# Encoder layer: gated recurrence, spatial gating, routed experts, per-token embeddings

A Trainium2 kernel in raw Bass, and a series of changes to it. Each change is traced through the code, then its result is given.

The kernel runs 768 tokens, as six tiles of 128, through a mixing stage with a bidirectional gated recurrence and a spatial gating branch, then through sixteen routed experts, an embedding branch and a final norm. Each engine has its own instruction stream, and counting semaphores alone order the streams. Outside the expert rounds, each PSUM result is a numbered group in one of eight banks: `filled` counts finished groups, `act_drained` and `dve_drained` count the drains, and `wait_bank` holds a group until the one eight places earlier is drained. The large weight matrices pass through the six slots of `ring`; `split_high` writes a float32r high part and `split_low` the remainder, so that `product3` forms each product in three passes. Large buffers are shared over time, for example `v_tm` and `gr` in `regN`, and many have an F32 name and an F32R name.

## The inputs

The reference program's inputs, by name, type and shape:

~~~text
x_prompt: float32 [1, 256, 1024]
x_sample: float32 [1, 512, 1024]
p_prompt: float32 [1, 1, 256, 256]
p_sample: float32 [1, 1, 512, 256]
g_mix: float32 [1, 1024]
w_in: float32 [1, 1024, 2048]
conv_w: float32 [1, 4, 512]
conv_b: float32 [1, 512]
lru_w_a: float32 [1, 2, 8, 64, 64]
lru_b_a: float32 [1, 2, 512]
lru_w_x: float32 [1, 2, 8, 64, 64]
lru_b_x: float32 [1, 2, 512]
lru_lambda: float32 [1, 2, 512]
sgu_ln_g: float32 [1, 512]
sgu_ln_b: float32 [1, 512]
sgu_w_s: float32 [1, 8, 128, 128]
sgu_b_s: float32 [1, 8, 128]
g_rec_out: float32 [1, 512]
g_sgu_out: float32 [1, 512]
w_out: float32 [1, 1024, 1024]
g_ffn: float32 [1, 1024]
w_router_group: float32 [1, 1024, 4]
b_router_group: float32 [1, 4]
w_router_expert: float32 [1, 1024, 16]
b_router_expert: float32 [1, 16]
w_exp_gate: float32 [1, 16, 1024, 512]
w_exp_up: float32 [1, 16, 1024, 512]
w_exp_down: float32 [1, 16, 512, 1024]
g_ple: float32 [1, 1024]
w_ple_gate: float32 [1, 1024, 1024]
w_ple_proj: float32 [1, 256, 1024]
g_final: float32 [1024]
~~~

## The kernel

This version passes the check below. Parts that the changes do not touch are left out, as marked.

~~~python
from contextlib import ExitStack
import concourse.bass as bass
from concourse import mybir
F32 = mybir.dt.float32
F32R = mybir.dt.float32r
BF16 = mybir.dt.bfloat16
I32 = mybir.dt.int32
ALU = mybir.AluOpType
ACT = mybir.ActivationFunctionType
AX = mybir.AxisListType
P = 128
D = 1024
KD = D // P
NPROMPT, NSAMPLE = 256, 512
NTOK = NPROMPT + NSAMPLE
NT = NTOK // P
SEGS = [(0, NPROMPT), (NPROMPT, NSAMPLE)]
DR = 512
C4 = DR // P
NH = 8
HD = DR // NH
NG, NEG = 4, 4
NE = NG * NEG
DE = 512
F4 = DE // P
DPLE = 256
EPS = 1e-6
CAP = 160
CAP2 = CAP - P
MAX_OVER = 2 * NTOK // CAP
NROUND = NE + MAX_OVER
NSLOT = NROUND * CAP
CLASSES = (64, 80, 96, 112, 128, 144, 160)
NYG = 8
MASKED = -3.0e38
CONV_W, CONV_B, B_A, B_X, LAM, G_REC, G_SGU, B_S = 0, 16, 20, 28, 36, 44, 48, 52
NPAR = 60
def hybrid_encoder_kernel(nc, x_prompt, x_sample, p_prompt, p_sample, g_mix, w_in, conv_w, conv_b, lru_w_a,
# ... lines 39 to 42 left out
    n2_dram = nc.dram_tensor("n2_scratch", (NTOK, D), F32, kind="Internal").ap()
    y_dram = nc.dram_tensor("y_scratch", (NSLOT, D), F32, kind="Internal").ap()
    def token_rows(prompt, sample, i):
        src, at = (prompt, i) if i < 2 else (sample, i - 2)
        return src[at * P:(at + 1) * P, :]
    with ExitStack() as ctx:
        def sb(name, shape, dt=F32):
            return ctx.enter_context(nc.sbuf_tensor(name, shape, dt))
        def sem(name):
            return ctx.enter_context(nc.semaphore(name))
        big_at = [(nc.sbuf_usable_end - 4 * (6 * 4096 + 3 * NT * D + 5 * NTOK + C4 * NTOK)) // 32 * 32]
        def region(name, shape):
            at = big_at[0]
            big_at[0] += 4 * shape[1] * (shape[2] if len(shape) > 2 else 1)
            return (nc.alloc_sbuf_tensor_at(name, shape, F32, offset=at),
                    nc.alloc_sbuf_tensor_at(name + "_r", shape, F32R, offset=at))
# ... lines 59 to 62 left out
        regR, _ = region("regR", [P, 5 * NTOK])
        regX, regXR = region("regX", [P, C4 * NTOK])
        wsT = sb("wsT", [P, NH, P])
        def slot3(s):
            return ring[:, s, :].rearrange("p (k n) -> p k n", k=KD)
        early = ring[:, 5, :]
        wbd = early[:, 0:2048]
        w_s = early[:, 2048:3072].rearrange("p (h s) -> p h s", h=NH)
        ln_g = early[:, 3072:3584]
        ln_b = early[:, 3584:4096]
        nT = regT[:, :].rearrange("p (k t) -> p k t", k=KD)
        nT_hi = regTR[:, :].rearrange("p (i k t) -> p k i t", i=NT, k=KD)
        nT_lo = hR[:, :, :].rearrange("p i (k t) -> p k i t", k=KD)
        ys_hi = regTR[:, 0:C4 * NTOK].rearrange("p (c t) -> p c t", c=C4)
        ys_lo = regTR[:, C4 * NTOK:2 * C4 * NTOK].rearrange("p (c t) -> p c t", c=C4)
        xc_hi = ringR[:, 2, 0:C4 * NTOK].rearrange("p (c t) -> p c t", c=C4)
        xc_lo = regXR[:, :].rearrange("p (c t) -> p c t", c=C4)
        SPLIT = {"xr": (0, 1), "v": (2, 3), "u": (4, 0), "gr": (1, 2), "wo0": (3, 4), "wo1": (0, 1)}
        n2T_buf = regR[:, 0:2 * D].rearrange("p (b k t) -> p b k t", b=2, k=KD)
        ntok = regN[:, :].rearrange("p (i d) -> p i d", i=NT)
        v_tm = regN[:, 0:NT * DR].rearrange("p (i d) -> p i d", i=NT)
        u_tm = regN[:, NT * DR:2 * NT * DR].rearrange("p (i d) -> p i d", i=NT)
        gr = regN[:, 0:C4 * NTOK].rearrange("p (c t) -> p c t", c=C4)
        TR, TI, A0, TT, HF = (regR[:, j * NTOK:(j + 1) * NTOK] for j in range(5))
        xc = regX[:, :].rearrange("p (c t) -> p c t", c=C4)
        ident = sb("ident", [P, P])
        zeros = sb("zeros", [P, 512])
        ones = sb("ones", [P, 2])
        gB = sb("gB", [P, D])
        par_rows = regR[0:NPAR, 0:P]
        chan = sb("chan", [P, NPAR])
        wr = sb("wr", [P, KD, NG + NE])
        br = sb("br", [P, NG + NE])
        tri = sb("tri", [P, P], BF16)
# ... lines 97 to 111 left out
        def tiny(n):
            at = taken[0]
            taken[0] += n
            assert taken[0] <= 400
            return small[:, at:at + n]
# ... lines 117 to 138 left out
        bank = [ctx.enter_context(nc.psum_tensor(f"bank{b}", [P, 512], F32)) for b in range(8)]
# ... lines 140 to 174 left out
        yg_in = [sem(f"yg_in{b}") for b in range(NYG)]
        p_in = sem("p_in")
        moe_added = sem("moe_added")
        gF_in, pgm_done = sem("gF_in"), sem("pgm_done")
        fin_sumsq, fin_rstd, fin_norm = sem("fin_sumsq"), sem("fin_rstd"), sem("fin_norm")
        stored = sem("stored")
        groups = [(f"nT{i}{j}", "dve") for i in range(NT) for j in range(2)]
        groups += [("par", "dve")]
        groups += [(f"xr{c}{s}", "dve") for c in range(C4) for s in range(2)]
        groups += [(f"wsT{j}", "act") for j in range(2)]
        fillers = [[f"v{2 * j + a}" for a in range(2)] for j in range(3)]
        fillers += [[f"u{2 * j + a}" for a in range(2)] for j in range(3)]
        gates_right = [f"gr{c}{s}" for c in range(C4) for s in range(2)]
        fillers += [[f"mix{hh}" for hh in range(NH)] + gates_right[:4], gates_right[4:]]
        for unit in range(8):
            groups += [(f"gate{unit}{g}{s}", "act") for g in range(2) for s in range(2)]
            groups += [(x, "dve" if x[:3] == "mix" else "act") for x in fillers[unit]]
        groups += [(f"ysT{c}{s}", "dve") for c in range(C4) for s in range(2)]
        first_half = [("s", i) for i in range(4)] + [("ssq", 0)] + [("r", i) for i in range(4)]
        first_half += [(g, i) for i in range(4, NT) for g in "sr"]
        groups += [("ssq" if g == "ssq" else f"out{i}0{g}", "dve") for g, i in first_half]
        pT_groups = [(f"pT{k}{s}", "act" if s else "dve") for k in range(2) for s in range(2)]
        for i in range(NT + 2):
            if i < NT:
                groups += [(f"out{i}1{g}", "dve") for g in "sr"]
            if i == NT:
# ... lines 201 to 211 left out
        NGROUP = len(groups)
# ... lines 213 to 225 left out
        drainer = dict(allgroups)
        def ps(name):
            return bank[number[name] % 8]
        def wait_full(eng, name):
            eng.wait_ge(filled, number[name] + 1)
        def wait_drained(eng, name):
            eng.wait_ge(act_drained if drainer[name] == "act" else dve_drained, drain_count[name])
        def wait_bank(pe, name):
            n = number[name]
            if n >= 8 and not NGROUP <= n < NGROUP + 8:
                wait_drained(pe, allgroups[n - 8][0])
        class Chain:
            def __init__(self, eng, s):
                self.eng, self.sem, self.n = eng, s, 0
            def link(self, ins):
                self.n += 1
                ins.then_inc(self.sem, 1)
                self.eng.wait_ge(self.sem, self.n)
        ssum, rstd = tiny(6 * 3), tiny(6 * 3)
        fsum, frstd = tiny(6), tiny(6)
# ... lines 246 to 253 left out
        def tiny(n):
            at = taken[0] - first
            taken[0] += n
            assert at + n <= 5 * NTOK - 2900
            return regR[:, 2900 + at:2900 + at + n]
# ... lines 259 to 273 left out
        T_NUM, T_EXP, T_COUNT = 0, 1, 16
        def yg(n):
            b = n % NYG
            return ring[:, 4 + b // 4, (b % 4) * D:(b % 4 + 1) * D]
        def moe_slots(par):
            return (1, 2, 3) if par == 0 else (4, 5, 0)
        QW = 1024
        def split_high(act, unit):
            lo, hi = SPLIT[unit]
            act.wait_ge(ring_in[lo], 32 if unit == "wo1" else 16)
            for q in range(4):
                c = slice(q * QW, (q + 1) * QW)
                nc.scalar.activation(ringR[:, hi, c], ring[:, lo, c], ACT.Copy).then_inc(hi_ready[unit], 1)
        def split_low(eng, engine, unit, quarters=range(4)):
            lo, hi = SPLIT[unit]
            for q in quarters:
                c = slice(q * QW, (q + 1) * QW)
                eng.wait_ge(hi_ready[unit], q + 1)
                engine.tensor_tensor(ringR[:, lo, c], ring[:, lo, c], ringR[:, hi, c].bitcast(F32), ALU.subtract).then_inc(lo_ready[unit], 1)
        def both_parts(unit):
            return tuple(ringR[:, s, :].rearrange("p (k n) -> p k n", k=KD) for s in reversed(SPLIT[unit]))
        block = ctx.enter_context(nc.Block())
        @block.sync
        def _(sp):
            for i in range(NT):
                sp.dma_start(h[:, i, :], token_rows(x_prompt, x_sample, i)).then_inc(x_in[i], 16)
                if i == 0:
                    sp.dma_start(gB[:], g_mix[0].partition_broadcast(P)).then_inc(gB_in, 16)
            def load_in(s, col):
                sp.dma_start(slot3(s), w_in[:, col:col + DR].rearrange("(k p) n -> p k n", p=P)).then_inc(ring_in[s], 16)
            rows = lambda w, pat, **kw: w.rearrange(pat, **kw)
# ... lines 305 to 325 left out
            sp.dma_start(br[:, NG:], b_router_expert[0].partition_broadcast(P)).then_inc(wr_in, 16)
            wait_full(sp, f"xr{C4 - 1}1")
            load_in(1, DR)
            sp.wait_ge(consts, 16)
            more_rows = y_dram[NE * CAP:, :]
            whole = MAX_OVER * CAP // P
            for j in range(2):
                cols = slice(j * 512, (j + 1) * 512)
                sp.dma_start(more_rows[0:whole * P, cols].rearrange("(a p) d -> p a d", p=P),
                             zeros[:, :].unsqueeze(1).to_broadcast([P, whole, 512])).then_inc(zeroed, 16)
                sp.dma_start(more_rows[whole * P:, cols], zeros[0:MAX_OVER * CAP - whole * P, :]).then_inc(zeroed, 16)
            sp.wait_ge(v_ready, NT)
            wait_drained(sp, "wsT1")
            for i in range(NT):
                sp.dma_start(p_tm[:, i, :], token_rows(p_prompt, p_sample, i)).then_inc(p_in, 16)
            for j, (s, last) in enumerate(((3, "v5"), (0, "u5"))):
                wait_full(sp, last)
                sp.dma_start(slot3(s), w_out[:, j * 512:(j + 1) * 512].rearrange("(k p) n -> p k n", p=P)).then_inc(ring_in[s], 16)
            wait_full(sp, f"gr{C4 - 1}1")
            for i in range(NT):
                sp.dma_start(h[:, i, :], token_rows(x_prompt, x_sample, i)).then_inc(x_in[i], 16)
            def load_weights(s, src, e, waits):
                for sm, value in waits:
                    sp.wait_ge(sm, value)
                w = src[bass.ds(e, 1), :, :].rearrange("a r n -> (a r) n")
                dst = ring[:, s, :].rearrange("p (k n) -> p k n", k=F4) if src is w_exp_down else slot3(s)
                sp.dma_start(dst, w.rearrange("(k p) n -> p k n", p=P)).then_inc(ring_in[s], 16)
            def load_expert(par, e, waits):
                for s, src, wait in zip(moe_slots(par), (w_exp_gate, w_exp_up, w_exp_down), waits):
                    load_weights(s, src, e, wait)
# ... lines 356 to 389 left out
        def _(pool):
            nc.gpsimd.memset(wbd, 0.0).then_inc(consts, 1)
            nc.gpsimd.memset(zeros[:], 0.0).then_inc(consts, 1)
            nc.gpsimd.memset(ident[:], 0.0).then_inc(consts, 1)
            nc.gpsimd.memset(tri[:], 1.0).then_inc(consts, 1)
            pool.wait_ge(consts, 4)
            nc.gpsimd.affine_select(out=ident[:], in_=ident[:], compare_op=ALU.not_equal, fill=1.0, base=0,
                                    pattern=[[-1, P]], channel_multiplier=1).then_inc(consts, 1)
            nc.gpsimd.affine_select(out=tri[:], in_=tri[:], compare_op=ALU.is_gt, fill=0.0, base=0,
                                    pattern=[[1, P]], channel_multiplier=-1).then_inc(consts, 1)
            nc.gpsimd.memset(ones[:], 1.0).then_inc(consts, 1)
            nc.gpsimd.memset(onesb[:], 1.0).then_inc(consts, 1)
            nc.gpsimd.memset(nhalf, -0.5).then_inc(consts, 1)
            nc.gpsimd.memset(rankm[:, NE:NE + 2, :], -1.0).then_inc(consts, 1)
            nc.gpsimd.iota(iota[:], pattern=[[1, CAP]], base=0, channel_multiplier=0,
                           allow_small_or_imprecise_dtypes=True).then_inc(consts, 1)
# ... lines 406 to 409 left out
            nc.gpsimd.iota(tokid[:, :, 0:1], pattern=[[0, NT], [0, 1]], base=0, channel_multiplier=1,
                           allow_small_or_imprecise_dtypes=True).then_inc(consts, 1)
            nc.gpsimd.iota(tokid[:, :, 1:2], pattern=[[P, NT], [0, 1]], base=0, channel_multiplier=0,
                           allow_small_or_imprecise_dtypes=True).then_inc(consts, 1)
            nc.gpsimd.iota(iota4[:], pattern=[[1, 4]], base=-4, channel_multiplier=0,
                           allow_small_or_imprecise_dtypes=True).then_inc(consts, 1)
            ch = Chain(pool, pool_seq)
            pool.wait_ge(consts, 16)
            def rstd_of(src, dst, n, scale, out_sem):
                ch.link(nc.gpsimd.tensor_scalar(src, src, scale, EPS, ALU.mult, ALU.add))
                nc.gpsimd.tensor_tensor(dst, src, nhalf[:, 0:n], ALU.pow).then_inc(out_sem, 1)
            def norm_rstd(k, tiles=range(NT)):
                for i in tiles:
                    pool.wait_ge(sumsq_done, k * NT + i + 1)
                    a = k * NT + i
                    rstd_of(ssum[:, a:a + 1], rstd[:, a:a + 1], 1, 1.0 / D, rstd_done)
            norm_rstd(0)
            split_low(pool, nc.gpsimd, "xr", (2,))
            split_low(pool, nc.gpsimd, "v")
            split_low(pool, nc.gpsimd, "u")
            for i in range(NT):
                pool.wait_ge(ln_var, i + 1)
                ch.link(nc.gpsimd.tensor_scalar(lvar[:, i:i + 1], mv[:, 2 * i + 1:2 * i + 2], 1.0, EPS, ALU.mult, ALU.add))
                nc.gpsimd.tensor_tensor(lrstd[:, i:i + 1], lvar[:, i:i + 1], nhalf[:, 0:1], ALU.pow).then_inc(ln_rstd, 1)
            split_low(pool, nc.gpsimd, "gr")
            pool.wait_ge(us_sq, NT)
            rstd_of(usum, urstd, NT, 1.0 / DR, us_rstd)
            split_low(pool, nc.gpsimd, "wo0")
            wait_drained(pool, "ssq")
            rstd_of(rsum, rrstd, NT, 1.0 / DR, rr_rstd)
            norm_rstd(1)
            pool.wait_ge(n2_stored, 16 * NT)
            def gather(r, par, ids_at):
                pool.wait_ge(ids_ready, 2 * (ids_at + 1))
                pool.sem_inc(gather_go, 1)
                nc.gpsimd.indirect_dma_start(moe["xg", par], None, n2_dram,
                                             bass.IndirectOffsetOnAxis(ap=idsi[:, par, 0:1], axis=0)).then_inc(gathered[par], 16)
                nc.gpsimd.indirect_dma_start(moe["xg2", par], None, n2_dram,
                                             bass.IndirectOffsetOnAxis(ap=idsi[0:CAP2, par, 1:2], axis=0)).then_inc(gathered[par], 16)
            wait_full(pool, f"route{NT - 1}")
            gather(0, 0, 0)
            gather(1, 1, 1)
            with pool.Fori(1, NE // 2 + 1) as i:
                for par in range(2):
                    r = 2 * i + par
                    pool.wait_ge(t_full, 3 * (r - 1))
                    gather(r, par, r)
            more = pool.value_load(table[0:1, T_NUM:T_NUM + 1], min_val=0, max_val=MAX_OVER)
            with pool.If(more > 0):
                with pool.Fori(0, more) as j:
                    pool.wait_ge(t_full, 3 * (NE + 1 + j))
                    gather(NE + j, 0, NE + 2 + j)
            pool.wait_ge(yhi_full, NE + more)
            pool.wait_ge(thi_full, NE + more)
            pool.wait_ge(y_stored[0], 32 * (NE // 2 + more))
            pool.wait_ge(y_stored[1], 32 * (NE // 2))
            pool.sem_inc(gather_go, 1)
            for i in range(NT):
                for a in range(2):
                    n = 2 * i + a
                    if n >= NYG:
                        pool.wait_ge(moe_added, n - NYG + 1)
                    nc.gpsimd.indirect_dma_start(yg(n), None, y_dram,
                                                 bass.IndirectOffsetOnAxis(ap=slots[:, a, i:i + 1], axis=0)).then_inc(yg_in[n % NYG], 16)
                if i >= NYG // 2 - 1:
                    norm_rstd(2, [i - NYG // 2 + 1])
            for i in range(NT + 1):
                if NT - NYG // 2 + 1 <= i + 2 < NT:
                    norm_rstd(2, [i + 2])
                if i >= 1:
                    pool.wait_ge(fin_sumsq, i)
                    rstd_of(fsum[:, i - 1:i], frstd[:, i - 1:i], 1, 1.0 / D, fin_rstd)
        @block.tensor
        def _(pe):
            pe.wait_ge(consts, 16)
            def transposes(name, parts):
                wait_bank(pe, name)
                at = 0
                for src, n in parts:
                    q = nc.tensor.transpose(ps(name)[:src.shape[1], at:at + n], src, ident[0:n, 0:n])
                    at += n
                q.then_inc(filled, 1)
            def product(name, out, pairs):
                wait_bank(pe, name)
                for k, (a, b) in enumerate(pairs):
                    q = nc.tensor.matmul(out, a, b, start=(k == 0), stop=(k == len(pairs) - 1))
                q.then_inc(filled, 1)
            def product3(name, out, terms):
                wait_bank(pe, name)
                passes = [(a[i], b[j]) for a, b in terms for i, j in ((0, 0), (0, 1), (1, 0))]
                for n, (a, b) in enumerate(passes):
                    q = nc.tensor.matmul(out, a, b, start=(n == 0), stop=(n == len(passes) - 1))
                q.then_inc(filled, 1)
            def n_cols(k, i0, n):
                return nT_hi[:, k, i0:i0 + n, :], nT_lo[:, k, i0:i0 + n, :]
            def n_tile(k, i):
                return nT_hi[:, k, i, :], nT_lo[:, k, i, :]
            def norm_transposes(prefix, k, tiles=range(NT)):
                for i in tiles:
                    pe.wait_ge(norm_done, k * NT + i + 1)
                    for j in range(2):
                        transposes(f"{prefix}{i}{j}", [(ntok[:, i, (4 * j + a) * P:(4 * j + a + 1) * P], P) for a in range(4)])
# ... lines 512 to 514 left out
            for i in range(NT):
                for j in range(2):
                    wait_drained(pe, f"nT{i}{j}")
            pe.wait_ge(lo_ready["xr"], 4)
            def channel_major(unit, c, s):
                t0, n = SEGS[s]
                name = f"{unit}{c}{s}"
                w = both_parts(unit)
                product3(name, ps(name)[:, 0:n], [([x[:, k, c * P:(c + 1) * P] for x in w], n_cols(k, t0 // P, n // P)) for k in range(KD)])
# ... lines 524 to 529 left out
            def filler(name):
                if name[0] in "vu":
                    i, w = int(name[1]), both_parts(name[0])
                    pe.wait_ge(lo_ready[name[0]], 4)
                    product3(name, ps(name)[:, :], [(n_tile(k, i), [x[:, k, :] for x in w]) for k in range(KD)])
                elif name[:3] == "mix":
# ... lines 536 to 541 left out
                else:
                    pe.wait_ge(lo_ready["gr"], 4)
                    channel_major("gr", int(name[2]), int(name[3]))
            for unit in range(8):
                c, d = unit // 2, unit % 2
                wait_drained(pe, f"xr{c}1")
                if unit == 0:
                    pe.wait_ge(wbd_in, 16 * 8)
# ... lines 550 to 556 left out
            for c in range(C4):
                for s, tiles in enumerate(((0, 1, 2, 3), (4, 5))):
                    if c == 0:
                        pe.wait_ge(us_scaled, tiles[-1] + 1)
                    transposes(f"ysT{c}{s}", [(u_tm[:, i, c * P:(c + 1) * P], P) for i in tiles])
            def out_product(i, j, g):
                w = both_parts(f"wo{j}")
                src, row = ((xc_hi, xc_lo), 0) if g == "r" else ((ys_hi, ys_lo), C4)
                name = f"out{i}{j}{g}"
                product3(name, ps(name)[:, :], [([x[:, c, i * P:(i + 1) * P] for x in src], [x[:, row + c, :] for x in w]) for c in range(C4)])
            for c in range(C4):
                for s in range(2):
                    wait_drained(pe, f"ysT{c}{s}")
            pe.wait_ge(lo_ready["wo0"], 4)
            for g, i in first_half:
                if g != "ssq":
# ... lines 573 to 580 left out
                q.then_inc(filled, 1)
                pe.wait_ge(rec_g, C4)
            pe.wait_ge(lo_ready["wo1"], 4)
            pe.wait_ge(wr_in, 16 * 4)
            for i in range(NT + 2):
# ... lines 586 to 630 left out
            def hidden(f, par, n):
                sg, su, _ = moe_slots(par)
                half, col = f // 2, (f % 2) * 256
                for b, s in ((2 * half, sg), (2 * half + 1, su)):
                    for k in range(KD):
                        q = nc.tensor.matmul(bank[b][:, col:col + n], slot3(s)[:, k, f * P:(f + 1) * P], moe["xT", par][:, k, 0:n],
                                             start=(k == 0), stop=(k == KD - 1))
                return q
            def down(out, par, lo, n, j, chunks):
                w = ring[:, moe_slots(par)[2], :].rearrange("p (k n) -> p k n", k=F4)
                for f in chunks:
                    q = nc.tensor.matmul(out[0:n, :], hid[:, f, lo:lo + n], w[:, f, j * 512:(j + 1) * 512],
                                         start=(f == 0), stop=(f == F4 - 1))
                return q
# ... lines 645 to 662 left out
                    def body(n, half=half):
                        hidden(2 * half, par, n)
                        hidden(2 * half + 1, par, n).then_inc(gu_full, 1)
# ... lines 666 to 702 left out
            def main_round(i, par, first):
                r = 2 * i + par
                loads = [16 * (before[s] + 1 + i) for s in moe_slots(par)]
                count = 32 * (i + 1) if par == 0 else 32 * (i + 2)
                one_round(r, par, loads, None if first else r - 1, (None, r + 1, count))
# ... lines 708 to 729 left out
            def embed(i):
                for j in range(2):
                    name = f"pp{i}{j}"
                    product(name, ps(name)[:, :], [(pT[:, k, i * P:(i + 1) * P], ring[:, 3, k * D + j * 512:k * D + (j + 1) * 512]) for k in range(2)])
# ... lines 734 to 737 left out
            for i in range(NT + 1):
# ... lines 739 to 742 left out
                if i >= 1:
                    for j in range(2):
                        wait_drained(pe, f"n3T{i - 1}{j}")
                    for j in range(2):
                        name = f"pg{i - 1}{j}"
                        product(name, ps(name)[:, :], [(nT[:, k, (i - 1) * P:i * P], slot3((1, 2)[j])[:, k, :]) for k in range(KD)])
        @block.scalar
        def _(act):
            ch = Chain(act, act_seq)
            def sumsq(i, dst, ready, value, done=sumsq_done):
                act.wait_ge(ready, value)
                nc.scalar.activation(ntok[:, i, :], h[:, i, :], ACT.Square, accum_out=dst).then_inc(done, 1)
            def drain(name, out, func=ACT.Identity, view=None, **kw):
                wait_full(act, name)
                nc.scalar.activation(out, ps(name)[:, 0:out.free_size()] if view is None else view, func, **kw).then_inc(act_drained, 1)
            def high_nT(i):
                for j in range(2):
                    name = f"nT{i}{j}"
                    wait_full(act, name)
                    nc.scalar.activation(nT_hi[:, 4 * j:4 * j + 4, i, :], ps(name)[:, :].rearrange("p (k t) -> p k t", k=4),
                                         ACT.Copy).then_inc(nT_high, 1)
            def drain_norm(prefix, tiles=range(NT)):
                for i in tiles:
                    name = f"{prefix}{i}1"
                    drain(name, nT[:, 4:8, i * P:(i + 1) * P], view=ps(name)[:, :].rearrange("p (k t) -> p k t", k=4))
            for i in range(NT + 2):
                if i < NT:
                    sumsq(i, ssum[:, i:i + 1], x_in[i], 16)
                if i >= 2:
                    high_nT(i - 2)
            split_high(act, "xr")
            act.wait_ge(halves_ready, 1)
            nc.scalar.activation(lexp, lab, ACT.Exp, scale=-1.0).then_inc(exp_lam, 1)
            act.wait_ge(norm_done, NT)
            act.dma_start(gB[:], g_ffn[0].partition_broadcast(P)).then_inc(gB_in, 16)
            split_high(act, "v")
            for j in range(2):
                name = f"wsT{j}"
                drain(name, wsT[:, 4 * j:4 * j + 4, :], view=ps(name)[:, :].rearrange("p (h t) -> p h t", h=4))
            split_high(act, "u")
            def fill(name):
                if name[0] == "v":
                    drain(name, v_tm[:, int(name[1]), :], ACT.Gelu_apprx_tanh)
                elif name[0] == "u":
                    drain(name, u_tm[:, int(name[1]), :], ACT.Gelu_apprx_tanh)
                elif name[:2] == "gr":
                    t0, n = SEGS[int(name[3])]
                    wait_full(act, "mix7")
                    drain(name, gr[:, int(name[2]), t0:t0 + n], ACT.Gelu_apprx_tanh)
            for unit in range(8):
# ... lines 793 to 799 left out
                        act.wait_ge(rec_sum, unit // 2)
                for g, dst in enumerate((TR, TI)):
                    for s, (t0, n) in enumerate(SEGS):
                        drain(f"gate{unit}{g}{s}", dst[:, t0:t0 + n], ACT.Tanh, scale=0.5, bias=hb[:, g * 8 + col:g * 8 + col + 1])
                act.wait_ge(act_drained, drain_count[f"gate{unit}01"])
                nc.scalar.activation(A0, TR, ACT.Exp, scale=c4[:, col:col + 1], bias=c4[:, col:col + 1]).then_inc(rec_exp, 1)
                nc.scalar.activation(TT, TR, ACT.Tanh, scale=c2[:, col:col + 1], bias=c2[:, col:col + 1]).then_inc(rec_exp, 1)
                def root():
                    act.wait_ge(rec_m2, unit + 1)
                    nc.scalar.activation(TR, TR, ACT.Sqrt, scale=0.25).then_inc(rec_mult, 1)
                if unit == 3:
                    split_high(act, "gr")
                if unit >= 6:
                    root()
                for name in fillers[unit]:
                    fill(name)
                if unit < 6:
                    root()
                if unit == 6:
                    act.wait_ge(zeroed, 16 * 4)
                    for i in range(NT):
                        act.wait_ge(dve_drained, drain_count["mix7"])
                        nc.scalar.activation(zeros[:, :], u_tm[:, i, :], ACT.Square, accum_out=usum[:, i:i + 1]).then_inc(us_sq, 1)
                        act.wait_ge(us_sq, i + 1)
                    split_high(act, "wo0")
            for c in range(C4):
                for s, (t0, n) in enumerate(((0, 512), (512, 256))):
                    name = f"ysT{c}{s}"
                    wait_full(act, name)
                    nc.scalar.activation(ys_hi[:, c, t0:t0 + n], ps(name)[:, 0:n], ACT.Copy,
                                         scale=chan[:, G_SGU + c:G_SGU + c + 1]).then_inc(ys_high, 1)
            for c in range(C4):
                act.wait_ge(rec_y, c + 1)
                nc.scalar.activation(gr[:, c, :], xc[:, c, :], ACT.Square).then_inc(rec_sq, 1)
            for c in range(C4):
                nc.scalar.activation(xc_hi[:, c, :], xc[:, c, :], ACT.Copy, scale=chan[:, G_REC + c:G_REC + c + 1]).then_inc(rec_high, 1)
            split_high(act, "wo1")
            wait_full(act, "ssq")
# ... lines 838 to 852 left out
            def turned(part, par, t_at):
# ... lines 854 to 857 left out
                else:
                    nc.scalar.activation(moe["xT", par][:, :, P:CAP],
                                         bank[4][:, 0:KD * CAP2].rearrange("p (k s) -> p k s", k=KD), ACT.Copy).then_inc(t_drained, 1)
            def silu_half(r, half, first):
                act.wait_ge(gu_full, 2 * r + half + 1)
                if not first:
                    act.wait_ge(hid_done, 2 * r - 1 + half)
                nc.scalar.activation(silu[:, 2 * half:2 * half + 2, :],
                                     bank[2 * half][:, :].rearrange("p (f s) -> p f s", f=2)[:, :, 0:CAP], ACT.Silu).then_inc(silu_done, 1)
# ... lines 867 to 900 left out
            def take_embed(i):
                for j in range(2):
                    drain(f"pp{i}{j}", pp_sb[2 * i + j])
# ... lines 904 to 908 left out
            for i in range(-2, NT + 1):
# ... lines 910 to 917 left out
                for j in range(2):
# ... lines 919 to 922 left out
                    wait_full(act, name)
                    nc.scalar.activation(sig[:, n % 2, :], ps(name)[:, :], ACT.Sigmoid).then_inc(act_drained, 1)
                sumsq(i - 1, fsum[:, i - 1:i], h_ready, 2 * i, fin_sumsq)
        @block.vector
        def _(dve):
            ch = Chain(dve, dve_seq)
            link = ch.link
            V = nc.vector
            def drain(name, make):
                wait_full(dve, name)
                make(ps(name)).then_inc(dve_drained, 1)
            def normalise(k, i, gain_loads, src, scale):
                dve.wait_ge(rstd_done, k * NT + i + 1)
                dve.wait_ge(gB_in, 16 * gain_loads)
                V.scalar_tensor_tensor(out=ntok[:, i, :], in0=h[:, i, :], scalar=scale[:, src:src + 1], in1=gB[:],
                                       op0=ALU.mult, op1=ALU.mult).then_inc(norm_done, 1)
            def drain_norm(prefix, tiles=range(NT)):
                for i in tiles:
                    drain(f"{prefix}{i}0", lambda b, i=i: V.tensor_copy(nT[:, 0:4, i * P:(i + 1) * P], b[:, :].rearrange("p (k t) -> p k t", k=4)))
            def low_nT(i):
                for j in range(2):
                    dve.wait_ge(nT_high, 2 * i + j + 1)
                    drain(f"nT{i}{j}", lambda b: V.tensor_tensor(nT_lo[:, 4 * j:4 * j + 4, i, :], b[:, :].rearrange("p (k t) -> p k t", k=4),
                                                                 nT_hi[:, 4 * j:4 * j + 4, i, :].bitcast(F32), ALU.subtract))
            for i in range(NT):
                normalise(0, i, 1, i, rstd)
                if i >= 2:
                    low_nT(i - 2)
            low_nT(NT - 2)
            low_nT(NT - 1)
            split_low(dve, V, "xr", (0, 1, 3))
            drain("par", lambda b: V.tensor_copy(chan[:, :], b[:, 0:NPAR]))
            dve.wait_ge(dve_drained, drain_count["par"])
            link(V.tensor_scalar(nlam, chan[:, LAM:LAM + 8], -1.0, None, ALU.mult))
            V.tensor_tensor(lab, chan[:, LAM:LAM + 8], nlam, ALU.max).then_inc(halves_ready, 1)
            link(V.tensor_scalar(hb, chan[:, B_A:B_A + 16], 0.5, None, ALU.mult))
            for c in range(C4):
                if c == 1:
                    dve.wait_ge(exp_lam, 1)
                    link(V.tensor_scalar(lden, lexp, 2.0, None, ALU.add))
                    link(V.reciprocal(lden, lden))
                    link(V.tensor_tensor(ls, lexp, lden, ALU.mult))
                    link(V.tensor_tensor(ls2, ls, ls, ALU.mult))
# ... lines 966 to 984 left out
            def fill(name):
                if name[0] == "v":
                    i = int(name[1])
                    v = v_tm[:, i, :]
                    dve.wait_ge(act_drained, drain_count[name])
                    dve.wait_ge(ln_in, 32)
                    link(V.bn_stats(bn[:, 6 * i:6 * i + 6], v))
                    V.bn_aggr(mv[:, 2 * i:2 * i + 2], bn[:, 6 * i:6 * i + 6]).then_inc(ln_var, 1)
                    dve.wait_ge(ln_rstd, i + 1)
                    link(V.tensor_scalar(v, v, mv[:, 2 * i:2 * i + 1], lrstd[:, i:i + 1], ALU.subtract, ALU.mult))
                    link(V.tensor_tensor(v, v, ln_g, ALU.mult))
                    V.tensor_tensor(v, v, ln_b, ALU.add).then_inc(v_ready, 1)
                elif name[:3] == "mix":
                    hh = int(name[3])
                    if hh == 0:
                        dve.wait_ge(act_drained, drain_count["u5"])
                    uu = u_tm[:, :, hh * HD:(hh + 1) * HD]
                    drain(name, lambda b: V.scalar_tensor_tensor(out=uu, in0=b[:, 0:NT * HD].rearrange("p (i c) -> p i c", i=NT),
                                                                 scalar=chan[:, B_S + hh:B_S + hh + 1], in1=uu, op0=ALU.add, op1=ALU.mult))
            for unit in range(8):
# ... lines 1005 to 1015 left out
                for s, (t0, n) in enumerate(SEGS):
                    if d == 0:
                        q = V.tensor_tensor_scan(HF[:, t0:t0 + n], A0[:, t0:t0 + n], TI[:, t0:t0 + n], 0.0, ALU.mult, ALU.add)
                    else:
                        rev = slice(t0 + n - 1, t0 - 1 if t0 else None, -1)
                        q = V.tensor_tensor_scan(TT[:, rev], A0[:, rev], TI[:, rev], 0.0, ALU.mult, ALU.add)
                    q.then_inc(scan_part, 1)
                dve.wait_ge(scan_part, 2 * (unit + 1))
                if d == 1:
                    V.tensor_tensor(xc[:, c, :], HF, TT, ALU.add).then_inc(rec_sum, 1)
                if unit == 6:
                    dve.wait_ge(us_rstd, 1)
                    for i in range(NT):
                        V.tensor_scalar(u_tm[:, i, :], u_tm[:, i, :], urstd[:, i:i + 1], None, ALU.mult).then_inc(us_scaled, 1)
            for c in range(C4):
                for s, (t0, n) in enumerate(((0, 512), (512, 256))):
                    dve.wait_ge(ys_high, 2 * c + s + 1)
                    drain(f"ysT{c}{s}", lambda b: V.scalar_tensor_tensor(out=ys_lo[:, c, t0:t0 + n], in0=b[:, 0:n], scalar=chan[:, G_SGU + c:G_SGU + c + 1],
                                                                         in1=ys_hi[:, c, t0:t0 + n].bitcast(F32), op0=ALU.mult, op1=ALU.subtract))
            for c in range(C4):
                dve.wait_ge(rec_sum, c + 1)
                dve.wait_ge(act_drained, drain_count[f"gr{c}1"])
                V.tensor_tensor(xc[:, c, :], xc[:, c, :], gr[:, c, :], ALU.mult).then_inc(rec_y, 1)
            for c in range(C4):
                dve.wait_ge(rec_high, c + 1)
                V.scalar_tensor_tensor(out=xc_lo[:, c, :], in0=xc[:, c, :], scalar=chan[:, G_REC + c:G_REC + c + 1],
                                       in1=xc_hi[:, c, :].bitcast(F32), op0=ALU.mult, op1=ALU.subtract).then_inc(rec_g, 1)
            def add_out(i, j, g):
                hs = h[:, i, j * 512:(j + 1) * 512]
                name = f"out{i}{j}{g}"
                if g == "r":
                    drain(name, lambda b: V.scalar_tensor_tensor(out=hs, in0=b[:, :], scalar=rrstd[:, i:i + 1], in1=hs, op0=ALU.mult, op1=ALU.add))
                else:
                    drain(name, lambda b: V.tensor_tensor(hs, b[:, :], hs, ALU.add))
                dve.wait_ge(dve_drained, drain_count[name])
            for n, (g, i) in enumerate(first_half):
                if g == "ssq":
                    drain("ssq", lambda b: V.tensor_copy(rsum, b[:, 0:NT]))
                    dve.wait_ge(rr_rstd, 1)
                    continue
                if n < 4 or i >= 4:
                    dve.wait_ge(x_in[i], 32)
                add_out(i, 0, g)
                if n == 8:
                    split_low(dve, V, "wo1")
            dve.wait_ge(wr_in, 64)
            def take_n2T(i):
                drain(f"n2T{i}0", lambda b: V.tensor_copy(n2T_buf[:, i % 2, 0:4, :], b[:, :].rearrange("p (k t) -> p k t", k=4)))
            def take_logits(i):
                drain(f"route{i}", lambda b: V.tensor_tensor(logit[:, i, :], b[:, 0:NG + NE], br[:, :], ALU.add))
# ... lines 1066 to 1084 left out
            def first_max(x, mx, idx, onehot4):
                link(V.tensor_reduce(mx, x, AX.X, ALU.max))
                link(V.tensor_tensor(cand, x, b3(mx), ALU.is_equal))
                link(V.scalar_tensor_tensor(out=cand, in0=cand, scalar=-4.0, in1=idx4, op0=ALU.mult, op1=ALU.add))
                link(V.tensor_reduce(idx, cand, AX.X, ALU.min))
                link(V.tensor_tensor(onehot4, idxm, b3(idx), ALU.is_equal))
# ... lines 1091 to 1097 left out
            first_max(el2, m2, i2, one2)
            V.tensor_tensor(m2, m2, m1, ALU.subtract).then_inc(route_max, 1)
            dve.wait_ge(route_max, 1)
            for oh, one in ((oh1, one1), (oh2, one2)):
# ... lines 1102 to 1110 left out
            def make_onehot(at, e, ramp):
                if not (isinstance(at, int) and at == 0):
                    dve.wait_ge(ids_full, at)
                V.tensor_tensor(onehot, ramp.unsqueeze(1).to_broadcast([P, NT, CAP]),
                                rankm[:, bass.ds(e, 1), :].rearrange("p a i -> p (a i)").unsqueeze(2).to_broadcast([P, NT, CAP]),
                                ALU.is_equal).then_inc(onehot_ready, 1)
# ... lines 1117 to 1126 left out
            link(V.tensor_copy(rank, ranks))
            V.tensor_copy(nexp, ps("rank")[:, NT * NE:(NT + 1) * NE]).then_inc(dve_drained, 1)
            take_ids(0, 0, None)
            make_onehot(1, 1, iota[:])
# ... lines 1131 to 1178 left out
            def hid_half(r, half):
                dve.wait_ge(silu_done, 2 * r + half + 1)
                V.tensor_tensor(hid[:, 2 * half:2 * half + 2, :], silu[:, 2 * half:2 * half + 2, :],
                                bank[2 * half + 1][:, :].rearrange("p (f s) -> p f s", f=2)[:, :, 0:CAP], ALU.mult).then_inc(hid_done, 1)
            def y_out(r, par, store_count):
                dve.wait_ge(ylo_full, r + 1)
                if store_count is not None:
                    dve.wait_ge(y_stored[par], store_count)
                V.tensor_copy(moe["y", par][:, 0:512], bank[6][:, :]).then_inc(ylo_drained, 1)
                dve.wait_ge(tlo_full, r + 1)
                V.tensor_copy(moe["y2", par][:, 0:512], bank[4][0:CAP2, :]).then_inc(ylo_drained, 1)
            dve.wait_ge(routed, 1)
            def main_round(i, par):
                r = 2 * i + par
                hid_half(r, 0)
                take_ids(r + 2, par, 32 * (i + 1))
                hid_half(r, 1)
                y_out(r, par, None if isinstance(i, int) else 32 * i)
# ... lines 1197 to 1215 left out
            def final_norm(i):
                dve.wait_ge(fin_rstd, i + 1)
                dve.wait_ge(gF_in, 16)
                V.scalar_tensor_tensor(out=ntok[:, i, :], in0=h[:, i, :], scalar=frstd[:, i:i + 1], in1=gF,
                                       op0=ALU.mult, op1=ALU.mult).then_inc(fin_norm, 1)
# ... lines 1221 to 1246 left out
_INS = ["x_prompt", "x_sample", "p_prompt", "p_sample", "g_mix", "w_in", "conv_w", "conv_b", "lru_w_a", "lru_b_a",
# ... lines 1248 to 1250 left out
_SQUEEZE = {"x_prompt": 1, "x_sample": 1, "p_prompt": 2, "p_sample": 2, "w_in": 1, "conv_w": 1, "lru_w_a": 1,
# ... lines 1252 to 1254 left out
def kernel(**inputs):
# ... lines 1256 to 1261 left out
    for name in _INS:
# ... lines 1263 to 1265 left out
        args.append(nc.dram_tensor(f"in_{name}", a.shape, _mybir.dt.from_np(a.dtype), kind="ExternalInput").ap())
    for name, n in (("y_prompt", NPROMPT), ("y_sample", NSAMPLE)):
        args.append(nc.dram_tensor(name, (n, D), F32, kind="ExternalOutput").ap())
# ... lines 1269 to 1272 left out
~~~

## The check

Each version is built for the chip and then run in the instruction-level simulator with its race detector on. The run must end, and the outputs must be finite and agree with the reference within bounds. A version can fail by a data race (a PSUM bank conflict among them), a semaphore race, a deadlock, NaN or inf, wrong values, a read of memory that it has not written, or a refusal by the build. The simulator fills memory that was never written with NaN and refuses most reads of bytes that still belong to an earlier tile.

## Change 1, to the kernel above

~~~diff
--- before.py
+++ after.py
@@ -184,8 +184,7 @@
         groups += [(f"wsT{j}", "act") for j in range(2)]
         fillers = [[f"v{2 * j + a}" for a in range(2)] for j in range(3)]
         fillers += [[f"u{2 * j + a}" for a in range(2)] for j in range(3)]
-        gates_right = [f"gr{c}{s}" for c in range(C4) for s in range(2)]
-        fillers += [[f"mix{hh}" for hh in range(NH)] + gates_right[:4], gates_right[4:]]
+        fillers += [[f"mix{hh}" for hh in range(NH)], [f"gr{c}{s}" for c in range(C4) for s in range(2)]]
         for unit in range(8):
             groups += [(f"gate{unit}{g}{s}", "act") for g in range(2) for s in range(2)]
             groups += [(x, "dve" if x[:3] == "mix" else "act") for x in fillers[unit]]
@@ -284,9 +283,9 @@
             for q in range(4):
                 c = slice(q * QW, (q + 1) * QW)
                 nc.scalar.activation(ringR[:, hi, c], ring[:, lo, c], ACT.Copy).then_inc(hi_ready[unit], 1)
-        def split_low(eng, engine, unit, quarters=range(4)):
+        def split_low(eng, engine, unit):
             lo, hi = SPLIT[unit]
-            for q in quarters:
+            for q in range(4):
                 c = slice(q * QW, (q + 1) * QW)
                 eng.wait_ge(hi_ready[unit], q + 1)
                 engine.tensor_tensor(ringR[:, lo, c], ring[:, lo, c], ringR[:, hi, c].bitcast(F32), ALU.subtract).then_inc(lo_ready[unit], 1)
@@ -424,7 +423,6 @@
                     a = k * NT + i
                     rstd_of(ssum[:, a:a + 1], rstd[:, a:a + 1], 1, 1.0 / D, rstd_done)
             norm_rstd(0)
-            split_low(pool, nc.gpsimd, "xr", (2,))
             split_low(pool, nc.gpsimd, "v")
             split_low(pool, nc.gpsimd, "u")
             for i in range(NT):
@@ -755,21 +753,18 @@
             def drain(name, out, func=ACT.Identity, view=None, **kw):
                 wait_full(act, name)
                 nc.scalar.activation(out, ps(name)[:, 0:out.free_size()] if view is None else view, func, **kw).then_inc(act_drained, 1)
-            def high_nT(i):
+            def drain_norm(prefix, tiles=range(NT)):
+                for i in tiles:
+                    name = f"{prefix}{i}1"
+                    drain(name, nT[:, 4:8, i * P:(i + 1) * P], view=ps(name)[:, :].rearrange("p (k t) -> p k t", k=4))
+            for i in range(NT):
+                sumsq(i, ssum[:, i:i + 1], x_in[i], 16)
+            for i in range(NT):
                 for j in range(2):
                     name = f"nT{i}{j}"
                     wait_full(act, name)
                     nc.scalar.activation(nT_hi[:, 4 * j:4 * j + 4, i, :], ps(name)[:, :].rearrange("p (k t) -> p k t", k=4),
                                          ACT.Copy).then_inc(nT_high, 1)
-            def drain_norm(prefix, tiles=range(NT)):
-                for i in tiles:
-                    name = f"{prefix}{i}1"
-                    drain(name, nT[:, 4:8, i * P:(i + 1) * P], view=ps(name)[:, :].rearrange("p (k t) -> p k t", k=4))
-            for i in range(NT + 2):
-                if i < NT:
-                    sumsq(i, ssum[:, i:i + 1], x_in[i], 16)
-                if i >= 2:
-                    high_nT(i - 2)
             split_high(act, "xr")
             act.wait_ge(halves_ready, 1)
             nc.scalar.activation(lexp, lab, ACT.Exp, scale=-1.0).then_inc(exp_lam, 1)
@@ -809,17 +804,16 @@
                     nc.scalar.activation(TR, TR, ACT.Sqrt, scale=0.25).then_inc(rec_mult, 1)
                 if unit == 3:
                     split_high(act, "gr")
-                if unit >= 6:
+                if unit == 7:
                     root()
                 for name in fillers[unit]:
                     fill(name)
-                if unit < 6:
+                if unit < 7:
                     root()
                 if unit == 6:
-                    act.wait_ge(zeroed, 16 * 4)
                     for i in range(NT):
                         act.wait_ge(dve_drained, drain_count["mix7"])
-                        nc.scalar.activation(zeros[:, :], u_tm[:, i, :], ACT.Square, accum_out=usum[:, i:i + 1]).then_inc(us_sq, 1)
+                        nc.scalar.activation(v_tm[:, i, :], u_tm[:, i, :], ACT.Square, accum_out=usum[:, i:i + 1]).then_inc(us_sq, 1)
                         act.wait_ge(us_sq, i + 1)
                     split_high(act, "wo0")
             for c in range(C4):
@@ -946,11 +940,10 @@
                                                                  nT_hi[:, 4 * j:4 * j + 4, i, :].bitcast(F32), ALU.subtract))
             for i in range(NT):
                 normalise(0, i, 1, i, rstd)
-                if i >= 2:
-                    low_nT(i - 2)
-            low_nT(NT - 2)
+                if i:
+                    low_nT(i - 1)
             low_nT(NT - 1)
-            split_low(dve, V, "xr", (0, 1, 3))
+            split_low(dve, V, "xr")
             drain("par", lambda b: V.tensor_copy(chan[:, :], b[:, 0:NPAR]))
             dve.wait_ge(dve_drained, drain_count["par"])
             link(V.tensor_scalar(nlam, chan[:, LAM:LAM + 8], -1.0, None, ALU.mult))
~~~

The change moves all `gr` fillers into unit 7, runs unit 6's `root()` after its fillers, writes the squares' scratch to `v_tm`, gives every `xr` quarter to Vector, and reorders the opening `nT` loops. Two things are to be checked: whether nothing live in `v_tm` or `gr` is overwritten by the squares, and whether `low_nT(i - 1)` never waits on `nT_high` in a cycle.

`v_tm` is `regN[:, 0:NT * DR]` and `gr` is `regN[:, 0:C4 * NTOK]`, the same 3072 words; `u_tm` begins at word 3072. Each Square stands behind `act.wait_ge(dve_drained, drain_count["mix7"])`. The Trainium skill, "TensorE: Matmul & The Clock Gate", says that matmuls complete in program order, so with `mix7` drained every `mix` product has finished reading. All eight `gr` drains are in `fillers[7]`, behind the squares on Activation, and `act.wait_ge(us_sq, i + 1)` completes each Square first. Nothing live is overwritten.

`low_nT(i - 1)` follows `normalise(0, i, 1, i, rstd)` and awaits `nT_high` up to 2i. Those copies need tile i - 1's transposes, which need `norm_done` i, raised one trip earlier. Activation's six `sumsq` calls wait on `x_in` only. Tiles 4 and 5 are groups 8 to 11; their banks need groups 0 to 3 drained, by `low_nT(0)` and `low_nT(1)`, issued trips earlier. Every wait points backwards.

Vector's four quarters bring `lo_ready["xr"]` to 4, and `unit == 7` with `unit < 7` gives one `root()` per unit.

Verdict: it passes the check.

Result: the version passed the check.

## Change 2, on top of change 1

~~~diff
--- before.py
+++ after.py
@@ -77,6 +77,9 @@
         ys_lo = regTR[:, C4 * NTOK:2 * C4 * NTOK].rearrange("p (c t) -> p c t", c=C4)
         xc_hi = ringR[:, 2, 0:C4 * NTOK].rearrange("p (c t) -> p c t", c=C4)
         xc_lo = regXR[:, :].rearrange("p (c t) -> p c t", c=C4)
+        xc_hi_f = ring[:, 2, 0:C4 * NTOK].rearrange("p (c t) -> p c t", c=C4)
+        ys_hi_f = regT[:, 0:C4 * NTOK].rearrange("p (c t) -> p c t", c=C4)
+        nT_hi_f = regT[:, :].rearrange("p (i k t) -> p k i t", i=NT, k=KD)
         SPLIT = {"xr": (0, 1), "v": (2, 3), "u": (4, 0), "gr": (1, 2), "wo0": (3, 4), "wo1": (0, 1)}
         n2T_buf = regR[:, 0:2 * D].rearrange("p (b k t) -> p b k t", b=2, k=KD)
         ntok = regN[:, :].rearrange("p (i d) -> p i d", i=NT)
@@ -288,7 +291,7 @@
             for q in range(4):
                 c = slice(q * QW, (q + 1) * QW)
                 eng.wait_ge(hi_ready[unit], q + 1)
-                engine.tensor_tensor(ringR[:, lo, c], ring[:, lo, c], ringR[:, hi, c].bitcast(F32), ALU.subtract).then_inc(lo_ready[unit], 1)
+                engine.tensor_tensor(ringR[:, lo, c], ring[:, lo, c], ring[:, hi, c], ALU.subtract).then_inc(lo_ready[unit], 1)
         def both_parts(unit):
             return tuple(ringR[:, s, :].rearrange("p (k n) -> p k n", k=KD) for s in reversed(SPLIT[unit]))
         block = ctx.enter_context(nc.Block())
@@ -937,7 +940,7 @@
                 for j in range(2):
                     dve.wait_ge(nT_high, 2 * i + j + 1)
                     drain(f"nT{i}{j}", lambda b: V.tensor_tensor(nT_lo[:, 4 * j:4 * j + 4, i, :], b[:, :].rearrange("p (k t) -> p k t", k=4),
-                                                                 nT_hi[:, 4 * j:4 * j + 4, i, :].bitcast(F32), ALU.subtract))
+                                                                 nT_hi_f[:, 4 * j:4 * j + 4, i, :], ALU.subtract))
             for i in range(NT):
                 normalise(0, i, 1, i, rstd)
                 if i:
@@ -1024,7 +1027,7 @@
                 for s, (t0, n) in enumerate(((0, 512), (512, 256))):
                     dve.wait_ge(ys_high, 2 * c + s + 1)
                     drain(f"ysT{c}{s}", lambda b: V.scalar_tensor_tensor(out=ys_lo[:, c, t0:t0 + n], in0=b[:, 0:n], scalar=chan[:, G_SGU + c:G_SGU + c + 1],
-                                                                         in1=ys_hi[:, c, t0:t0 + n].bitcast(F32), op0=ALU.mult, op1=ALU.subtract))
+                                                                         in1=ys_hi_f[:, c, t0:t0 + n], op0=ALU.mult, op1=ALU.subtract))
             for c in range(C4):
                 dve.wait_ge(rec_sum, c + 1)
                 dve.wait_ge(act_drained, drain_count[f"gr{c}1"])
@@ -1032,7 +1035,7 @@
             for c in range(C4):
                 dve.wait_ge(rec_high, c + 1)
                 V.scalar_tensor_tensor(out=xc_lo[:, c, :], in0=xc[:, c, :], scalar=chan[:, G_REC + c:G_REC + c + 1],
-                                       in1=xc_hi[:, c, :].bitcast(F32), op0=ALU.mult, op1=ALU.subtract).then_inc(rec_g, 1)
+                                       in1=xc_hi_f[:, c, :], op0=ALU.mult, op1=ALU.subtract).then_inc(rec_g, 1)
             def add_out(i, j, g):
                 hs = h[:, i, j * 512:(j + 1) * 512]
                 name = f"out{i}{j}{g}"
~~~

The change replaces the `.bitcast(F32)` reads of the high parts in the low-part subtractions with F32 views of `ring` and `regT`. Two things are to be checked: whether `nT_hi_f`, `ys_hi_f` and `xc_hi_f` address the same bytes in the same order as the views they replace, and whether `hi_ready`, `nT_high`, `ys_high` and `rec_high` order each write before its read through the other tensor.

`nT_hi_f` applies `p (i k t) -> p k i t` to `regT`, as `nT_hi` does to `regTR`. `ys_hi_f` takes words 0 to 3071 of `regT`, `xc_hi_f` the first 3072 of `ring` slot 2, each in the layout it replaces. `region` places both names of a pair at one offset, so the addresses agree. The order holds too: the reads wait for `2 * i + j + 1` on `nT_high`, `2 * c + s + 1` on `ys_high`, `c + 1` on `rec_high` and `q + 1` on `hi_ready`, each raised by the writing instruction.

What decides is ownership of the bytes. Activation's Copy of `nT00` writes words 0 to 511 through `regTR`. Vector's `low_nT(0)` then reads them through `regT`, a different tensor, where `.bitcast(F32)` had stayed on `regTR`. The simulator refuses most reads of bytes that still belong to another tensor, and a Vector subtract's input is among them.

The other three reads break the same rule later: Vector's `xr` split follows every `low_nT`, and Pool's `v` split needs `hi_ready["v"]`, which Activation raises after `halves_ready`. A chip would read the right, ordered bytes.

Verdict: it reads memory that it has not written, or goes out of bounds.

Result: the version read memory that it had not written, or went out of bounds.

~~~text
RuntimeError: Attempt to read data for sbuf tensor regT_53 (id: 10) accessed memory that's potentially conflicting with
  - regT_r_54 (line 58, 
~~~

## Change 3, on top of change 1

~~~diff
--- before.py
+++ after.py
@@ -283,9 +283,9 @@
             for q in range(4):
                 c = slice(q * QW, (q + 1) * QW)
                 nc.scalar.activation(ringR[:, hi, c], ring[:, lo, c], ACT.Copy).then_inc(hi_ready[unit], 1)
-        def split_low(eng, engine, unit):
+        def split_low(eng, engine, unit, quarters=range(4)):
             lo, hi = SPLIT[unit]
-            for q in range(4):
+            for q in quarters:
                 c = slice(q * QW, (q + 1) * QW)
                 eng.wait_ge(hi_ready[unit], q + 1)
                 engine.tensor_tensor(ringR[:, lo, c], ring[:, lo, c], ringR[:, hi, c].bitcast(F32), ALU.subtract).then_inc(lo_ready[unit], 1)
@@ -804,16 +804,17 @@
                     nc.scalar.activation(TR, TR, ACT.Sqrt, scale=0.25).then_inc(rec_mult, 1)
                 if unit == 3:
                     split_high(act, "gr")
-                if unit == 7:
+                if unit >= 6:
                     root()
                 for name in fillers[unit]:
                     fill(name)
-                if unit < 7:
+                if unit < 6:
                     root()
                 if unit == 6:
+                    act.wait_ge(zeroed, 16 * 4)
                     for i in range(NT):
                         act.wait_ge(dve_drained, drain_count["mix7"])
-                        nc.scalar.activation(v_tm[:, i, :], u_tm[:, i, :], ACT.Square, accum_out=usum[:, i:i + 1]).then_inc(us_sq, 1)
+                        nc.scalar.activation(zeros[:, :], u_tm[:, i, :], ACT.Square, accum_out=usum[:, i:i + 1]).then_inc(us_sq, 1)
                         act.wait_ge(us_sq, i + 1)
                     split_high(act, "wo0")
             for c in range(C4):
~~~

The change restores the `quarters` parameter of `split_low`, calls `root()` before the fillers in unit 6, and sends the squares' scratch output to `zeros` after a wait on `zeroed`. Two things are to be checked: whether every reader that needs `zeros` to hold zeros has finished before the first Square, and whether `rec_m2` reaches 7 without needing anything Activation issues after `root()` in unit 6.

The printed readers of `zeros` are Sync's four DMAs, two per `j`, storing 11 blocks of 128 rows and 32 further rows. Each carries `.then_inc(zeroed, 16)`, and `act.wait_ge(zeroed, 16 * 4)` asks for all 64. The Trainium skill, "DMA: Bandwidth & Descriptors", says that only the full count means all data has landed, so the source reads are over. Sync issues them behind group 20 (`xr31`) and `consts`, both earlier than unit 6. A Square writes 512 columns, the width of `zeros`, and `act.wait_ge(us_sq, i + 1)` separates the six.

`fillers[6]` holds only the eight `mix` names, and Activation's `fill` has branches for `v`, `u` and `gr`. The filler loop issues nothing in unit 6, so `root()` ahead of it occupies the same point in the stream as behind it. The squares follow; their `us_sq` reaches Vector through `us_rstd`, which Vector awaits only after unit 6's scans, so `rec_m2` at 7 does not depend on them.

`unit < 6` and `unit >= 6` give one `root()` in each of eight units. No printed call passes `quarters`, so each split still counts four.

Verdict: it passes the check.

Result: the version passed the check.

## Change 4, on top of change 1

~~~diff
--- before.py
+++ after.py
@@ -288,7 +288,7 @@
             for q in range(4):
                 c = slice(q * QW, (q + 1) * QW)
                 eng.wait_ge(hi_ready[unit], q + 1)
-                engine.tensor_tensor(ringR[:, lo, c], ring[:, lo, c], ringR[:, hi, c].bitcast(F32), ALU.subtract).then_inc(lo_ready[unit], 1)
+                engine.tensor_tensor(ringR[:, lo, c], ring[:, lo, c], ring[:, hi, c], ALU.subtract).then_inc(lo_ready[unit], 1)
         def both_parts(unit):
             return tuple(ringR[:, s, :].rearrange("p (k n) -> p k n", k=KD) for s in reversed(SPLIT[unit]))
         block = ctx.enter_context(nc.Block())
~~~

The change makes `split_low` read the high part through `ring[:, hi, c]` in place of `ringR[:, hi, c].bitcast(F32)`. Two things are to be checked: whether `ring` and `ringR` name the same bytes, so that the operand is the rounded value `split_high` wrote, and whether `hi_ready[unit]` orders that write through `ringR` before the read through `ring` on both Pool and Vector.

`region` makes two tensors with `offset=at`, one F32 and one F32R under `name + "_r"`, and `big_at` reserves `6 * 4096` words for the six slots once. `ring[:, hi, c]` and `ringR[:, hi, c]` therefore name the same bytes, and the bits there are the rounded copy. The order holds as well: `split_high` increments `hi_ready[unit]` on the Copy itself, and `eng.wait_ge(hi_ready[unit], q + 1)` precedes each subtract, on Vector for `xr` and `wo1` and on Pool for `v`, `u`, `gr` and `wo0`.

What decides is which tensor the bytes belong to. For `xr`, `SPLIT` gives lo 0 and hi 1. Activation writes words 0 to 1023 of slot 1 through `ringR`; Vector's quarter 0 then reads them through `ring`. The old operand was `ringR` with a bitcast, still the tensor that wrote them. The other input, `ring[:, lo, c]`, was loaded by DMA through `ring` and is accepted.

The simulator refuses most reads of bytes that belong to another tensor, a Vector subtract's input among them, so the first `xr` subtract stops the run. Only that rule is broken; a chip would read the right bytes.

Verdict: it reads memory that it has not written, or goes out of bounds.

Result: the version read memory that it had not written, or went out of bounds.

~~~text
RuntimeError: Attempt to read data for sbuf tensor ring_49 (id: 6) accessed memory that's potentially conflicting with
  - ring_r_50 (line 58, 
~~~
